# A change to a kernel

A Trainium2 kernel in Tile. Each change is traced through the code before it is run; then its result is given, and at the end why.

## The inputs

From the reference program:

~~~python
D_MODEL = 1024
BATCH = 1
SEQ = 256
DEPTH = 4
N_MIXERS = 3
NORM_EPS = 1e-6
HG_HEADS = 8
HG_DK = D_MODEL // HG_HEADS
HG_DV = D_MODEL // HG_HEADS
HG_HK = HG_HEADS * HG_DK
HG_HV = HG_HEADS * HG_DV
HG_CHUNK = 16
FOX_HEADS = 16
FOX_DH = D_MODEL // FOX_HEADS
FOX_BLOCK = 128
SSM_DI = 2 * D_MODEL
SSM_HEADDIM = 64
SSM_HEADS = SSM_DI // SSM_HEADDIM
SSM_GROUPS = 8
SSM_STATE = 128
SSM_CONV = 4
SSM_CHUNK = 64
SSM_CONV_DIM = SSM_DI + 2 * SSM_GROUPS * SSM_STATE
SSM_IN = 2 * SSM_DI + 2 * SSM_GROUPS * SSM_STATE + SSM_HEADS
PEER_HEADS = 8
PEER_NKEYS = 128
PEER_EXPERTS = PEER_NKEYS * PEER_NKEYS
PEER_DKEY = 256
PEER_HALF = PEER_DKEY // 2
PEER_TOPK = 16
PEER_TOKEN_BLOCK = 128
N_HGRN = (DEPTH + 2) // 3
N_FOX = (DEPTH + 1) // 3
N_SSM = DEPTH // 3
kernel_name = 'hgrn2_fox_ssd_peer_interleaved_trunk'
_drawn_inputs = setup_inputs
def setup_inputs(seed: int = 0) -> dict:
    key = jax.random.key(seed)
    k = jax.random.split(key, 24)
    f32 = jnp.float32
    def nrm(i, shape, scale):
        return jax.random.normal(k[i], shape, f32) * scale
    dsc = D_MODEL ** -0.5
    dt0 = jnp.exp(jax.random.uniform(k[15], (N_SSM, SSM_HEADS), f32, math.log(1e-3), math.log(1e-1)))
    return {
        'x': nrm(0, (BATCH, SEQ, D_MODEL), 1.0),
        'norm_mix': 1.0 + nrm(1, (DEPTH, D_MODEL), 0.02),
        'norm_ffn': 1.0 + nrm(2, (DEPTH, D_MODEL), 0.02),
        'norm_final': 1.0 + nrm(3, (D_MODEL,), 0.02),
        'hgrn_lb_logits': nrm(4, (DEPTH, HG_HK), 0.5),
        'hgrn_w_in': nrm(5, (N_HGRN, D_MODEL, 2 * HG_HK + 2 * HG_HV), dsc),
        'hgrn_gnorm': 1.0 + nrm(6, (N_HGRN, HG_DV), 0.02),
        'hgrn_w_out': nrm(7, (N_HGRN, HG_HV, D_MODEL), HG_HV ** -0.5),
        'fox_w_in': nrm(8, (N_FOX, D_MODEL, 3 * D_MODEL + FOX_HEADS), dsc),
        'fox_b_f': jax.random.uniform(k[9], (N_FOX, FOX_HEADS), f32, 1.0, 6.0),
        'fox_w_out': nrm(10, (N_FOX, D_MODEL, D_MODEL), dsc),
        'ssm_w_in': nrm(11, (N_SSM, D_MODEL, SSM_IN), dsc),
        'ssm_conv_w': nrm(12, (N_SSM, SSM_CONV, SSM_CONV_DIM), SSM_CONV ** -0.5),
        'ssm_conv_b': nrm(13, (N_SSM, SSM_CONV_DIM), 0.02),
        'ssm_dt_bias': dt0 + jnp.log(-jnp.expm1(-dt0)),
        'ssm_a_log': jnp.log(jax.random.uniform(k[14], (N_SSM, SSM_HEADS), f32, 1.0, 16.0)),
        'ssm_d': 1.0 + nrm(16, (N_SSM, SSM_HEADS), 0.1),
        'ssm_gnorm': 1.0 + nrm(17, (N_SSM, SSM_DI), 0.02),
        'ssm_w_out': nrm(18, (N_SSM, SSM_DI, D_MODEL), SSM_DI ** -0.5),
        'peer_w_q': nrm(19, (DEPTH, D_MODEL, PEER_HEADS * PEER_DKEY), dsc),
        'peer_keys': nrm(20, (DEPTH, PEER_HEADS, 2, PEER_NKEYS, PEER_HALF), PEER_HALF ** -0.5),
        'peer_u': nrm(21, (DEPTH, PEER_EXPERTS, D_MODEL), dsc),
        'peer_v': nrm(22, (DEPTH, PEER_EXPERTS, D_MODEL), 0.05),
    }
def setup_inputs(seed=0):
    import zlib
    import numpy as np
    out = dict(_drawn_inputs(seed))
    spreads = {}
    factors = {'norm_ffn': 7.294, 'norm_final': 3.001, 'hgrn_gnorm': 2.963, 'ssm_gnorm': 3.658}
    for name, (base, spread) in spreads.items():
        noise = np.random.default_rng([zlib.crc32(name.encode()), seed]).standard_normal(out[name].shape)
        drawn = base * np.exp(spread * noise) if base else spread * noise
        out[name] = __import__('jax').numpy.asarray(drawn.astype(out[name].dtype))
    for name, factor in factors.items():
        out[name] = (out[name] * factor).astype(out[name].dtype)
    return out
~~~

## The kernel

This version passes the check below. Parts that the changes do not touch are left out, as marked.

~~~python
from contextlib import ExitStack
from itertools import chain
import numpy as np
import concourse.bass as bass
import concourse.tile as tile
from concourse import mybir
from concourse._compat import with_exitstack
F32 = mybir.dt.float32
BF16 = mybir.dt.bfloat16
I32 = mybir.dt.int32
U32 = mybir.dt.uint32
U8 = mybir.dt.uint8
# ... lines 13 to 15 left out
P = 128
T = 256
D = 1024
DC = D // P
DEPTH = 4
EPS = 1e-6
UNIT = 2048
HALF = UNIT // 2
TOPK = 16
NQ = TOPK // 2
NGB = 7
NRAW = 2
STAGES = 2 * DEPTH
KIND = ("hg", "fox", "ssd", "hg")
EARLY = {"hg": (0, 2, 4, 5, 8, 12, 16, 10), "fox": (0, 4, 8, 2, 10, 6, 15), "ssd": (0, 4, 8, 6, 29, 16, 21)}
# ... lines 31 to 39 stand in the diff
CONST = {}
def _constants():
    p = np.arange(P)[:, None]
    f = np.arange(P)[None, :]
    chunk_f = f // 32
    tri = (p <= f)
    tri256 = (p <= np.arange(256)[None, :])
    mid = chunk_f * 32 + 15
# ... lines 48 to 58 left out
    parts = [
        ("rb", np.concatenate(rb, axis=1)),
        ("after", (p > f)),
        ("iota", np.broadcast_to(np.arange(TOPK)[None, :], (P, TOPK))),
# ... lines 63 to 73 left out
def _in_units(w):
# ... lines 75 to 77 left out
    return np.ascontiguousarray(a).reshape((n // 512) * (c // 4), P, UNIT)
def _out_units(w):
# ... lines 80 to 82 left out
    return np.ascontiguousarray(a).reshape((n // 512) * (c // 4), P, UNIT)
# ... lines 84 to 90 left out
UNITS = {}
def _layout(x, norm_mix, norm_ffn, norm_final, hgrn_lb_logits, hgrn_w_in, hgrn_gnorm, hgrn_w_out,
# ... lines 93 to 95 left out
    a["x"] = np.ascontiguousarray(x.reshape(2, P, D))
# ... lines 97 to 99 left out
    for j in range(2):
        a[f"hg{j}"] = np.concatenate([_in_units(cols(hgrn_w_in[j], 2, 3, 0, 1, 4, 5, 6, 7)), _out_units(hgrn_w_out[j])])
    w = fox_w_in[0]
    a["fox"] = np.concatenate([_in_units(cols(w, 4, 5, 0, 2, 1, 3)), _out_units(fox_w_out[0])])
# ... lines 104 to 110 left out
    a["keys"] = np.ascontiguousarray(peer_keys.transpose(0, 4, 1, 2, 3)).reshape(DEPTH, P, UNIT)
    a["uv"] = np.concatenate([peer_u.reshape(-1, D), peer_v.reshape(-1, D)], axis=1)
# ... lines 113 to 124 left out
    a["par"] = np.ascontiguousarray(np.concatenate([q for _, q in parts], axis=1))
# ... lines 126 to 128 left out
         _rows(ssm_a_log[0])], axis=1))
    for name in ("hg0", "fox", "ssm"):
        UNITS[name[:3].rstrip("0")] = a[name].shape[0]
    return a
@with_exitstack
def trunk(ctx: ExitStack, tc: tile.TileContext, d: dict, out: bass.AP):
    nc = tc.nc
    SB = bass.MemoryType.PSUM
# ... lines 137 to 143 stand in the diff
    ncst = sum(n for _, n in CONST.values())
    npar = sum(n for _, n in PARAMS.values())
# ... lines 146 to 152 stand in the diff
    for name, n in sizes:
        at_[name] = arena[:, o_:o_ + n]
        o_ += n
    HB = [at_["h0"], at_["h1"]]
# ... lines 157 to 163 stand in the diff
    S0 = spot[:, 0:HALF].rearrange("p (h c k) -> p h c k", h=4, c=2)
    dve = [0.0]
    class Vector:
        def __getattr__(self, name):
            def f(o, *a, **k):
                dve[0] += 0.17 + 0.00102 * max([o.free_size()] + [i.free_size() for i in a if hasattr(i, "free_size")])
                return getattr(nc.vector, name)(o, *a, **k)
            return f
# ... lines 172 to 187 left out
    after = C("after")
# ... lines 189 to 194 left out
    def mm(o, w, m, start, stop):
        pe[0] += max(0.27, 0.0017 * m.free_size())
        nc.tensor.matmul(o, w, m, start=start, stop=stop)
    def turn(o, i):
        pe[0] += 0.27
        nc.tensor.transpose(o, i, ident)
    lone = [True]
    def hidden(s):
        return HB[(s - 1) % 2 if s else 0][:, 0:D]
    def spare_of(s):
# ... lines 205 to 211 stand in the diff
            assert at[0] <= most, (kind, at[0], most)
            return mix[:, o:o + n]
        return al
    def outer(kind, t):
        at = [0 if t else MIX - len(LATE[kind]) * UNIT]
        most = len(EARLY[kind]) * UNIT if t else MIX
        def al(n):
            o = at[0]
            at[0] += n
            assert at[0] <= most, (kind, at[0], most)
            return mix[:, o:o + n]
        return al
    def place(l, i):
        kind = KIND[l]
        if i in EARLY[kind] and (l or i != EARLY[kind][7]):
            o = EARLY[kind].index(i) * UNIT
        elif i in LATE[kind]:
            o = MIX - (len(LATE[kind]) - LATE[kind].index(i)) * UNIT
        else:
            return None
        return mix[:, o:o + UNIT]
    def bank():
        return psp.tile([P, 512], F32, name="ps")
    stream = []
    places = []
    for l in range(DEPTH):
        nm = ("hg%d" % (l // 3), "fox", "ssm", "hg%d" % (l // 3))[l]
        n = UNITS[KIND[l] if KIND[l] != "ssd" else "ssm"]
        for t in range(2):
            stream += [(nm, i) for i in range(n)]
            stream += [("wq%d" % l, i) for i in range(8)]
# ... lines 243 to 250 stand in the diff
    for u in range(28, len(stream)):
        t, l, i, where = places[u]
        if where is not None and not t:
            k = KIND[l]
            token = ("early" if i in EARLY[k] else "soon" if i in SOON[k] else "next" if i in NEXT[k] else "late"), l
            if token not in asked:
                asked.add(token)
                order.append(token)
# ... lines 259 to 261 left out
    raws = {}
    pos = [0, 0]
    def loads():
        while order:
            u = order[-1]
            if u == "rest":
                nc.sync.dma_start(cst, d["const"])
                nc.sync.dma_start(par, d["par"])
            elif u == "keys":
                nc.sync.dma_start(keys, d["keys"][0].rearrange("p (g k) -> p g k", g=16))
            elif not isinstance(u, int):
                if u not in over:
                    return
            else:
                nm, i = stream[u]
                t, _, _, r = places[u]
                own = r is not None or u in homes
                if r is None and u in homes:
                    r = homes[u]
                    if any(homes.get(v) is r for v in raws):
                        return
                elif r is None and pos[0] < NRAW:
                    pos[0] += 1
                    r = rawp.tile([P, UNIT], F32, name="raw")
                elif r is None:
                    return
# ... lines 288 to 294 stand in the diff
            order.pop()
    def free(what):
        over.add(what)
        loads()
# ... lines 299 to 305 stand in the diff
            pos[0] -= not raws.pop(u)[1]
            loads()
    def project(nm, ub, names):
        for key in names:
            b = pjp.tile([P, 512], F32, name="pj")
            for c in range(DC):
                quarter(nm, lambda w: mm(b, xT[:, c], w, c == 0, c == DC - 1))
                if c == DC - 1:
                    ub[key] = b
                yield
    def out_project(nm, yT, acc):
        n = len(yT)
        for g in range(n // 4):
            for e in range(2):
                if g == 0:
                    acc.append(pjp.tile([P, 512], F32, name="pj"))
                for i in range(4 * g, 4 * g + 4):
                    quarter(nm, lambda w: mm(acc[e], yT[i], w, i == 0, i == n - 1))
                    yield
    deferred = []
    later = deferred.append
    def flush():
        fs = deferred[:]
        deferred.clear()
        for f in fs:
            f()
    def slot(*fs):
        for f in fs:
            f()
        yield
        flush()
        yield
    class Plan:
# ... lines 339 to 345 left out
        def half(self, n, gen, ahead=True):
            for _ in range(2):
# ... lines 348 to 353 left out
        def run(self, most, ahead):
            units = sorted(self.units, key=lambda u: u[0])
            units.reverse()
            for n in range(max(self.slots) + 1):
                ps, fs = self.slots.get(n, ((), ()))
                ps = list(reversed(ps))
# ... lines 360 to 362 left out
                while due(n) or ps:
                    us = ps[-1][0] if ps and not due(n) else 0.86
                    if done and done + us > most:
# ... lines 366 to 370 left out
                    if due(n):
                        units.pop()[2]()
                    else:
                        ps.pop()[1]()
                while due(n + ahead) and units[-1][1] and done + 0.86 <= most:
                    units.pop()[2]()
                    done += 0.86
                yield from slot(lambda: deferred.extend(fs))
    def turned(src, use, n=4):
        b = bank().rearrange("p (c t) -> p c t", c=4)
        for c in range(n):
            turn(b[:, c], src[:, c * P:(c + 1) * P])
        later(lambda: use(b))
    def normed(h, t, acc, row, xn, alone=False):
        st = wk2.tile([P, 4], F32, name="st")
# ... lines 386 to 389 left out
        def add(e):
            if not alone:
                tm(h[:, es[e]], acc[e], h[:, es[e]], op=OP.add)
            elif e:
                vec.tensor_copy(h[:, es[e]], acc[e])
            else:
                nc.scalar.copy(h[:, es[e]], acc[e])
        def square(e):
            act(xn[:, es[e]], src[e], AF.Square, accum_out=st[:, e:e + 1])
        def root():
            if last and t:
                act(r, st[:, 1:2], AF.Sqrt, scale=1.0 / D, bias=st[:, 3:4])
                return
            tm(r, st[:, 0:1], st[:, 1:2], op=OP.add)
            act(r, r, AF.Sqrt, scale=1.0 / D, bias=eps)
        def scale():
            vec.reciprocal(r, r)
            for e in range(2):
                if last and t and e:
                    act(xn[:, es[e]], row[:, es[e]], AF.Copy, scale=r)
                elif last and t:
                    vec.tensor_scalar(xn[:, es[e]], row[:, es[e]], r, None, op0=OP.mult)
                elif last:
# ... lines 413 to 417 left out
        def weighed(q, b):
            c = slice(4 * q, 4 * q + 4)
            tm(xT[:, c], b, weights[:, 8 * row + 4 * q:8 * row + 4 * q + 4].unsqueeze(2).to_broadcast([P, 4, P]), op=OP.mult)
        both = [lambda e=e: square(e) for e in range(2)]
        if last and t:
            both.insert(0, lambda: act(spare, eps, AF.Sqrt))
            for e in range(2):
                both.insert(2 + 2 * e, lambda e=e: tm(row[:, es[e]], src[e], row[:, es[e]], op=OP.mult))
            both.insert(3, lambda: vec.tensor_scalar(st[:, 3:4], st[:, 0:1], 1.0 / D, EPS, op0=OP.mult, op1=OP.add))
        elif acc is not None:
            adds = [lambda e=e: add(e) for e in range(2)]
            if alone:
                yield from slot(lambda: deferred.extend(adds))
            else:
                both = [adds[0], both[0], adds[1], both[1]]
                if lone[0]:
                    both.insert(2, lambda: act(spare, eps, AF.Sqrt))
        yield from slot(lambda: deferred.extend(both))
        for f in (root, scale):
            yield from slot(lambda: later(f))
        if not last:
            yield from slot(*(lambda q=q: turned(xn[:, es[q]], lambda b: weighed(q, b)) for q in range(2)))
    def hgrn(l, t, carry):
        j = l // 3
        al = middle("hg")
        K, S = carry["xn"], al(D)
        al = outer("hg", t)
        LF, SG = al(D), al(D)
        QT = SG.rearrange("p (h t) -> p h t", h=8)
# ... lines 447 to 449 left out
        EI, QM, KM, QX, KX = (al(512).rearrange("p (h n) -> p h n", h=4) for _ in range(5))
        TM = al(512)
        AT = al(D).rearrange("p (h t) -> p h t", h=8)
        V, KD = al(D), al(D)
# ... lines 454 to 456 left out
        ms = wk2.tile([P, 2, 4], F32, name="ms")
# ... lines 458 to 460 left out
        def bounds():
# ... lines 462 to 468 left out
            vec.tensor_reduce(w[:, :, 5:6], w[:, :, 0:4], axis=AX.X, op=OP.add)
            vec.tensor_reduce(w[:, :, 6:7], w[:, :, 1:l + 1], axis=AX.X, op=OP.add)
            vec.reciprocal(w[:, :, 5:6], w[:, :, 5:6])
            tm(w[:, :, 7:8], w[:, :, 6:7], w[:, :, 5:6], op=OP.mult)
            for q in range(2):
                b = bank()
                for k in range(4):
                    mm(b[:, k * P:(k + 1) * P], w[:, q * 4 + k, 7:8].to_broadcast([P, P]), ident, True, True)
                nc.scalar.copy(LB[:, sl[q]], b)
# ... lines 478 to 480 left out
        def forget(g):
            act(K[:, sl[g]], ub.pop("f%d" % g), AF.Sigmoid)
        def bounded(g):
            if j:
                tm(K[:, sl[g]], K[:, sl[g]], OMLB[:, sl[g]], op=OP.mult)
                tm(K[:, sl[g]], K[:, sl[g]], LB[:, sl[g]], op=OP.add)
        def logs():
            act(LF, K, AF.Ln)
        def inputs():
            vec.tensor_scalar(K, K, -1.0, 1.0, op0=OP.mult, op1=OP.add)
        def decay_to_end(g):
            b = bank()
            mm(b, after, LF[:, sl[g]], True, True)
            later(lambda: act(KD[:, sl[g]], b, AF.Exp))
        def decayed(g):
            tm(KD[:, sl[g]], KD[:, sl[g]], K[:, sl[g]], op=OP.mult)
        def queries(g):
            act(TM, ub.pop("q%d" % g), AF.Copy, scale=float(P) ** -0.5)
        def queries_turn(g):
            turned(TM, lambda b: nc.scalar.copy(QT[:, 4 * g:4 * g + 4], b))
        def values(g):
            nc.scalar.copy(V[:, sl[g]], ub.pop("v%d" % g))
        def exponents(q, k):
            o = 0 if t else P
            b = bank()
            mm(b[:, o:], LF[:, (4 * q + k) * P:(4 * q + k + 1) * P], rb[:, o:], True, True)
            later(lambda: act(E4[:, k, o:], b[:, o:], AF.Exp))
            later(lambda: act(EI[:, k], b[:, P:2 * P], AF.Exp, scale=-1.0))
# ... lines 509 to 516 left out
        def queries_factors(q):
            qt = QT[:, q * 4:q * 4 + 4]
# ... lines 519 to 525 left out
        def intra(q):
            ba = bank().rearrange("p (h n) -> p h n", h=4)
            for k in range(4):
                mm(ba[:, k], KM[:, k], QM[:, k], True, True)
                for i, c in ((0, 0), (1, 2)):
                    mm(ba[c * 32:c * 32 + 32, k, c * 32 + 32:c * 32 + 64], KX[:, k, i * 32:i * 32 + 32],
                       QX[:, k, i * 32:i * 32 + 32], True, True)
                mm(ba[0:64, k, 64:128], KX[:, k, 64:128], QX[:, k, 64:128], True, True)
            later(lambda: vec.copy_predicated(AT[:, q * 4:q * 4 + 4], trimask[:, None, :].to_broadcast([P, 4, P]), ba))
        def state(q):
            b = bank()
            for k in range(4):
                hs = slice((q * 4 + k) * P, (q * 4 + k + 1) * P)
                mm(b[:, k * P:(k + 1) * P], KD[:, hs], V[:, hs], True, True)
            later(lambda: nc.scalar.copy(S[:, q * 4:q * 4 + 4], b.rearrange("p (h v) -> p h v", h=4)))
        def heads_out(q):
            b = ob[q] = bank()
            for k in range(4):
                hh = q * 4 + k
                hs = slice(hh * P, (hh + 1) * P)
                o = b[:, k * P:(k + 1) * P]
                mm(o, AT[:, hh], V[:, hs], True, t == 0)
                if t:
                    mm(o, QE[:, hh], S[:, hh], False, True)
            later(lambda: act(TM, b, AF.Square))
        def heads_mean(q):
            vec.tensor_reduce(ms[:, q], TM.rearrange("p (h n) -> p h n", h=4), axis=AX.X, op=OP.add)
            act(ms[:, q], ms[:, q], AF.Sqrt, scale=1.0 / P, bias=eps)
        def heads_scale(q):
            vec.reciprocal(ms[:, q], ms[:, q])
            tm(Y[q].rearrange("p (h n) -> p h n", h=4), ob.pop(q).rearrange("p (h n) -> p h n", h=4),
               ms[:, q].unsqueeze(2).to_broadcast([P, 4, P]), op=OP.mult)
        def gates(g):
            sg, b = SG[:, sl[g]], ub.pop("g%d" % g)
            act(sg, b, AF.Tanh, scale=0.5)
            gate_in[g] = b
        def gated(g):
            sg = SG[:, sl[g]]
            stt(sg, sg, 1.0, gate_in.pop(g), op0=OP.add, op1=OP.mult)
# ... lines 565 to 568 left out
        nm = "hg%d" % j
        if l and not t:
            p.at(14, free, ("soon", l))
        p.halves(range(16), project(nm, ub, ["f0", "f1", "q0", "q1", "v0", "v1", "g0", "g1"]))
# ... lines 573 to 587 left out
        for q in range(2):
# ... lines 589 to 595 left out
            elif t == 0:
# ... lines 597 to 633 left out
    def small_proj(w_, bias, use, mem):
        z, *w = (mem[:, i * 32:i * 32 + 32] for i in range(4))
        wv = w_.rearrange("p (c n) -> p c n", c=DC)
        def first():
            b = bank()
            for c in range(DC):
                mm(b[:, 0:32], xT[:, c], wv[:, c], c == 0, c == DC - 1)
            later(lambda: tm(z, b[:, 0:32], PR(bias), op=OP.add))
        def steps():
            yield from log1p_exp(z, w)
# ... lines 644 to 646 left out
    def fox(l, t, carry):
        al = middle("fox")
# ... lines 649 to 651 left out
        KT, V = [al(D)], [al(D)]
        gmem = al(P)
        al = outer("fox", t)
        if t:
            V.append(al(D))
            KT.append(al(D))
        KT = [k.rearrange("p (b t) -> p b t", b=8) for k in KT]
        QT = al(8 * P).rearrange("p (b t) -> p b t", b=8)
        SC = [al(512).rearrange("p (i s) -> p i s", i=2) for _ in range(4)]
        PT = [al(512).rearrange("p (i s t) -> p i s t", i=2, s=2) for _ in range(2)]
        TM = [al(512) for _ in range(2)]
# ... lines 663 to 665 left out
        def forget(z, w):
            lf = LF[:, t]
            vec.tensor_scalar(lf, z, 0.0, -1.0, op0=OP.min, op1=OP.mult)
            stt(lf, w, 2.0, lf, op0=OP.mult, op1=OP.add)
        gate = small_proj(wf, "bf", forget, gmem)
        def values(g):
            nc.scalar.copy(V[t][:, g * 512:(g + 1) * 512], ub.pop("v%d" % g))
        def queries(g):
            act(TM[0], ub.pop("q%d" % g), AF.Copy, scale=0.125)
        def queries_turn(g):
            turned(TM[0], lambda b: nc.scalar.copy(QT[:, 4 * g:4 * g + 4], b))
        def keys_(g):
            nc.scalar.copy(TM[1], ub.pop("k%d" % g))
        def keys_turn(g):
            turned(TM[1], lambda b: nc.scalar.copy(KT[t][:, 4 * g:4 * g + 4], b))
        def scores(j):
            bs = [bank() for _ in range(2)]
            for i, b in enumerate(bs):
                hh = 2 * j + i
                if t == 0:
                    mm(b[:, 0:P], LF[:, 0, hh:hh + 1].to_broadcast([P, P]), tri, True, False)
                else:
                    mm(b[:, 0:T], LF[:, 0, hh:hh + 1].to_broadcast([P, P]), tri256, True, False)
                    mm(b[:, P:T], LF[:, 1, hh:hh + 1].to_broadcast([P, P]), tri, False, False)
            for i, b in enumerate(bs):
                ps = slice(i * 64, i * 64 + 64)
                for s in range(nk):
                    mm(b[:, s * P:(s + 1) * P], QT[ps, j], KT[s][ps, j], False, s == nk - 1)
            later(lambda: shares(j, bs))
        def shares(j, bs):
            sc = SC[j % 4][:, :, 0:nk * P]
            st = sts[j] = wk2.tile([P, 4], F32, name="fst", bufs=4)
            for i, b in enumerate(bs):
                tm(sc[:, i], b[:, 0:nk * P], neg256[:, T - nk * P:T], op=OP.add)
            vec.tensor_reduce(st[:, 0:2], sc, axis=AX.X, op=OP.max, negate=True)
            for i in range(2):
                act(sc[:, i], sc[:, i], AF.Exp, bias=st[:, i:i + 1], accum_out=st[:, 2 + i:3 + i])
        def scaled(j):
            st, sc = sts.pop(j), SC[j % 4][:, :, 0:nk * P]
            vec.reciprocal(st[:, 2:4], st[:, 2:4])
            for i in range(2):
                vec.tensor_scalar(sc[:, i], sc[:, i], st[:, 2 + i:3 + i], None, op0=OP.mult)
        def scores_turn(j):
            sc = SC[j % 4]
            b = bank().rearrange("p (i s t) -> p i s t", i=2, s=2)
            for i in range(2):
                for s in range(nk):
                    turn(b[:, i, s], sc[:, i, s * P:(s + 1) * P])
            later(lambda: nc.scalar.copy(PT[j % 2][:, :, 0:nk], b[:, :, 0:nk]))
        def out_heads(j):
            b = bank()
            for s in range(nk):
                for i in range(2):
                    hs = slice((2 * j + i) * 64, (2 * j + i + 1) * 64)
                    mm(b[i * 64:i * 64 + 64, 0:P], V[s][:, hs], PT[j % 2][:, i, s], s == 0, s == nk - 1)
            later(lambda: nc.scalar.copy(YT[:, j], b[:, 0:P]))
        p = Plan()
        p.halves(range(12), project("fox", ub, ["v0", "v1", "q0", "k0", "q1", "k1"]))
# ... lines 724 to 732 left out
        for j in range(8):
            n = 9 + j + j // 4
            p.pe(n, scores, j, us=2.5 if t else 1.05)
# ... lines 736 to 738 left out
        gen = out_project("fox", [YT[:, i] for i in range(8)], acc)
        p.halves([16, 17, 21], gen, False)
        p.halves([22], gen)
        yield from p.run(*MOST[2 * l + t])
        carry["acc"] = acc
    def ssd(l, t, carry):
        al = middle("ssd")
# ... lines 746 to 751 left out
        S = al(2 * D)
        al = outer("ssd", t)
# ... lines 754 to 756 left out
        XB = [al(512) for _ in range(2)]
# ... lines 758 to 760 left out
        LM = [al(T).rearrange("p (i s) -> p i s", i=2) for _ in range(3)]
        SM = [al(T).rearrange("p (i s) -> p i s", i=2) for _ in range(2)]
# ... lines 763 to 775 left out
        def steps(z, w):
            vec.tensor_scalar(DT, z, 0.0, None, op0=OP.max)
            stt(DT, w, 2.0, DT, op0=OP.mult, op1=OP.add)
            stt(DA, DT, -1.0, ea, op0=OP.mult, op1=OP.mult)
        gate = small_proj(wdt, "dtb", steps, RR)
        def suffix():
            b = bank()
            mm(b[:, 0:32], tri if t else after, DA, True, True)
            later(lambda: act(suf, b[:, 0:32], AF.Exp))
# ... lines 785 to 791 left out
        def evac(k):
            nc.scalar.copy(UT, ub.pop(k))
        def evac_turn(k):
            u, c = U[k % 2], slice(col(k), col(k) + 4)
            later(lambda: vec.tensor_copy(u[:, :, 0:3], HALO[:, c]))
            turned(UT, lambda b: nc.scalar.copy(u[:, :, 3:131], b))
# ... lines 798 to 804 left out
        def taps(k, half):
            u, dst = U[k % 2], block(k)
            for s in (1, 2, 3):
                for i in (2 * half, 2 * half + 1):
                    b = col(k) + i
                    stt(dst[:, i], u[:, i, 3 - s:131 - s], cw[:, b, 3 - s:4 - s], dst[:, i], op0=OP.mult, op1=OP.add)
            if half:
                act(TH, dst, AF.Tanh)
        def silu(k):
            stt(block(k), TH, 1.0, block(k), op0=OP.add, op1=OP.mult)
        def products(j):
            b = bank().rearrange("p (g s) -> p g s", g=4)
            for i in range(2):
                mm(b[:, i], BT[:, 2 * j + i], CT[:, 2 * j + i], True, True)
            later(lambda: tm(CB, b[:, 0:2], tri[:, None, :].to_broadcast([P, 2, P]), op=OP.mult))
        def steps_of(x, j, w):
            return (x.rearrange("p (h c) -> p h c", h=8), w[:, 8 * j:8 * j + 8].unsqueeze(2).to_broadcast([P, 8, 64]))
        def inputs_turn(j):
            b = bank()
# ... lines 824 to 828 left out
            later(inputs)
        def before(j):
            b = bank()
            for i in range(2):
                g = 2 * j + i
                mm(b[:, i * T:(i + 1) * T], CT[:, g], S[:, g * T:(g + 1) * T], True, True)
# ... lines 835 to 837 left out
            later(use)
        def keys_turn(j):
            b = bank().rearrange("p (g s) -> p g s", g=4)
            for i in range(2):
                turn(b[:, i], BT[:, 2 * j + i])
            later(lambda: nc.scalar.copy(BK, b[:, 0:2]))
# ... lines 844 to 846 left out
        def state(j):
            b = bank()
            for i in range(2):
                mm(b[:, i * T:(i + 1) * T], BK[:, i], XB[j % 2][:, i * T:(i + 1) * T], True, True)
            later(lambda: nc.scalar.copy(S[:, j * 512:(j + 1) * 512], b))
# ... lines 852 to 854 left out
        def decay(q):
            b = bank().rearrange("p (i s) -> p i s", i=4)
            for i in range(2):
                mm(b[:, i], SM[q % 2][:, i], tri, True, True)
            later(lambda: act(LM[q % 3], b[:, 0:2], AF.Exp))
# ... lines 860 to 862 left out
        def head_out(q):
            b = bank()
            o = (q % 4) * P
            if t:
                mm(b[:, 0:P], YB[:, o:o + P], ident, True, False)
            for i in range(2):
                mm(b[i * 64:i * 64 + 64, 0:P], XB[q // 4 % 2][:, o + i * 64:o + i * 64 + 64], LM[q % 3][:, i], t == 0, True)
            later(lambda: stt(XT[:, q], XT[:, q], sd[:, q:q + 1], b[:, 0:P], op0=OP.mult, op1=OP.add))
        def gates(g):
            b = gate_in[g] = ub.pop("z%d" % g)
            act(Z[g], b, AF.Tanh, scale=0.5)
        def gates_times(g):
            stt(Z[g], Z[g], 1.0, gate_in.pop(g), op0=OP.add, op1=OP.mult)
        def gates_turn(g):
            y = XT[:, 4 * g:4 * g + 4]
            turned(Z[g], lambda b: stt(y, y, 0.5, b, op0=OP.mult, op1=OP.mult))
            later(lambda: act(SQ, y, AF.Square))
        def group_norm(g):
            b = sums[g] = bank()[:, 0:T]
            for i in range(2):
                for k in range(2):
                    mm(b[:, i * P:(i + 1) * P], C("mean128").to_broadcast([P, P]), SQ[:, 2 * i + k], k == 0, k == 1)
        def group_root(g):
            act(RR, sums.pop(g), AF.Sqrt, scale=0.5, bias=eps)
# ... lines 887 to 892 left out
        ins = [n for n in range(11) for _ in range(2)] + [11, 12, 13, 14, 15, 16, 17, 17, 18, 18]
# ... lines 894 to 922 left out
        for q, n in enumerate(heads):
# ... lines 924 to 931 left out
        for j, n in enumerate([24, 26, 29, 31]):
            p.pe(n, gates_turn, j)
            p.pe(n + 1, group_norm, j)
            p.at(n + 1, group_root, j)
            p.at(n + 2, group_scale, j)
        gen2 = out_project("ssm", [XT[:, i] for i in range(16)], acc)
        for n in range(62, 78):
            p.half(n // 2, gen2, False)
        yield from p.run(*MOST[2 * l + t])
# ... lines 941 to 947 stand in the diff
        QB = spare_of(s)[:, 0:512]
        QT = spare_of(s)[:, 512:D].rearrange("p (g t) -> p g t", g=4)
        def evac(g):
            nc.scalar.copy(QB, ub.pop(g))
        due = []
        def turns(g):
# ... lines 954 to 974 stand in the diff
                for c in range(2 * hh, 2 * hh + 2):
                    o = slice(c * P, c * P + P)
                    for k in range(DC):
# ... lines 978 to 988 stand in the diff
            yield from alone()
        p = Plan()
        gs = range(0 if s else 1, 4)
        p.halves(range(2 * len(gs)), project("wq%d" % l, ub, gs))
        for i, g in enumerate(gs):
            p.at(2 * i + 1, evac, g)
            p.pe(2 * i + 2, turns, g)
            p.pe(2 * i + 3, score, g, us=1.05)
        for n, _ in enumerate(p.run(*MOST[s])):
# ... lines 998 to 1000 left out
    def top16(chains):
        for k in range(2):
            r = slice(8 * k, 8 * k + 8)
            for dv, di, src in chains:
                vec.max(dv[:, r], src)
            yield
            for dv, di, src in chains:
                vec.max_index(di[:, r], dv[:, r], src)
            yield
            if k == 0:
                for dv, di, src in chains:
# ... lines 1012 to 1019 stand in the diff
            return
        yield from top16([(sv[:, c], si[:, c], raw(s, hh)[:, c]) for c in range(2)])
        vec.tensor_copy(sf, si)
        over_tops.add((s, hh))
    def route(s, hh):
        l = s // 2
# ... lines 1026 to 1038 stand in the diff
        igv = ig.rearrange("p c (q j) -> p c q j", j=2)
        places = [(slice(j * 64, j * 64 + 64), g, slice(g * 64, g * 64 + 64), j) for g in range(2) for j in range(2)]
        def sums(n):
            o = cs[:, 0:n, 0:n] if n == TOPK else cs.rearrange("p a b -> p (a b)")[:, 0:n * n].rearrange("p (a b) -> p a b", a=n)
            tm(o, sv[:, 0, 0:n].unsqueeze(2).to_broadcast([P, n, n]), sv[:, 1, 0:n][:, None, :].to_broadcast([P, n, n]),
               op=OP.add)
            return o.rearrange("p a b -> p (a b)")
        def parts(k, bits):
            vec.tensor_scalar(ab[:, 0, k], ti[:, k], bits, None, op0=OP.logical_shift_right)
            vec.tensor_scalar(ab[:, 1, k], ti[:, k], 2 ** bits - 1, None, op0=OP.bitwise_and)
            vec.tensor_copy(af[:, :, k], ab[:, :, k])
        def chosen(k, n):
            w = k.stop - k.start
            e = eq[:, :, 0:w, 0:n]
            tm(e, C("iota")[:, None, None, 0:n].to_broadcast([P, 2, w, n]), af[:, :, k].unsqueeze(3).to_broadcast([P, 2, w, n]),
               op=OP.is_equal)
            yield
            tm(e, e, sf[:, :, None, 0:n].to_broadcast([P, 2, w, n]), op=OP.mult)
            yield
            vec.tensor_reduce(af[:, :, k], e, axis=AX.X, op=OP.add)
            vec.tensor_scalar(ig[:, 0, k], af[:, 0, k], float(P), float(l * P * P), op0=OP.mult, op1=OP.add)
            tm(ig[:, 0, k], ig[:, 0, k], af[:, 1, k], op=OP.add)
# ... lines 1061 to 1067 stand in the diff
                vec.max_index(di[:, a], dv[:, a], src)
            few = sums(8)
            vec.tensor_copy(sf[:, :, a], si[:, :, a])
            vec.max(ts[:, a], few)
            vec.max_index(ti[:, a], ts[:, a], few)
            parts(a, 3)
            yield from chosen(a, 8)
            for o, g, i, j in places:
                vec.tensor_copy(ix[o, g, 0:4], igv[i, 0, 0:4, j])
            got[s, hh] = ix, gs, 4
            yield
            for dv, di, src in sides:
                vec.match_replace(src, dv[:, a], src, -3.0e38)
            for dv, di, src in sides:
# ... lines 1082 to 1087 stand in the diff
            vec.max(ts[:, b], many)
            vec.max_index(ti[:, b], ts[:, b], many)
            vec.tensor_scalar(m, ts[:, 0:1], -1.0, None, op0=OP.mult)
            act(ig[:, 1], ts, AF.Exp, bias=m, accum_out=z)
            parts(b, 4)
            yield from chosen(b, TOPK)
            for o, g, i, j in places:
                vec.tensor_copy(ix[o, g, 4:8], igv[i, 0, 4:8, j])
            vec.reciprocal(r, z)
            vec.tensor_scalar(ig[:, 1], ig[:, 1], r, None, op0=OP.mult)
            for o, g, i, j in places:
                vec.tensor_copy(gs[o, g, 1], igv[i, 1, :, j])
        else:
            every = sums(TOPK)
            yield
            yield from top16([(ts, ti, every)])
            parts(slice(0, TOPK), 4)
# ... lines 1105 to 1107 left out
            yield from chosen(slice(0, TOPK), TOPK)
            vec.reciprocal(r, z)
            vec.tensor_scalar(ig[:, 1], ig[:, 1], r, None, op0=OP.mult)
            yield
            for o, g, i, j in places:
                vec.tensor_copy(gs[o, g], igv[i, :, :, j])
            vec.tensor_copy(ix, gs[:, :, 0])
        got[s, hh] = ix, gs, NQ
    heads = [(s, hh) for s in range(STAGES) for hh in range(8)]
    cur = [None, None]
    jobs = []
# ... lines 1119 to 1130 stand in the diff
        while n > 0 and (cur[0] or jobs):
            if cur[0] is None:
                f, s, hh = jobs[-1]
                if f is tops_of and (s, hh) not in scored or f is route and routed[0] >= limit:
                    return
                jobs.pop()
                cur[0] = f(s, hh)
                cur[1] = f
            if next(cur[0], cur) is cur:
                cur[0] = None
                routed[0] += cur[1] is route
            n -= 1
    def repeated():
# ... lines 1144 to 1150 stand in the diff
                todo.append((XR[:, g, e * 512:(e + 1) * 512], b))
        return todo
    pairs = [(s, hh, q) for s, hh in heads for q in range(NQ)]
    acts = {}
    accs = {}
    sent = [0]
    LAST = 2 * NQ * 8 * (STAGES - 1)
    END = [GB[(LAST + k) % NGB] for k in range(NGB)] + [mix[:, o:o + 2 * D] for o in range(3 * D, MIX - 2 * D + 1, 2 * D)]
# ... lines 1159 to 1161 left out
        (s, hh, q), g = pairs[n // 2], n % 2
        nc.gpsimd.indirect_dma_start(buffer(n), None, d["uv"],
                                     bass.IndirectOffsetOnAxis(ap=got[s, hh][0][:, g, q:q + 1], axis=0))
    def known(i):
        s, hh, _ = pairs[i]
# ... lines 1167 to 1175 left out
    def dot(i, g):
        if g == 0:
            acts[i] = wk2.tile([P, 2, 2], F32, name="dots", bufs=4)
        u = buffer(2 * i + g)[:, 0:D]
        stt(u, u, 1.0, XR[:, g], op0=OP.mult, op1=OP.mult, accum_out=acts[i][:, 0, g:g + 1])
    def warm(n, b, x):
        for _ in range(n):
            nc.tensor.matmul(b, x[:, 0:P], x[:, 0:512], start=True, stop=True)
    def begin(s):
        accs[s] = [accp.tile([P, 512], F32, name="acc") for _ in range(2)]
# ... lines 1186 to 1188 left out
    def gated_diagonals(i):
        s, hh, q = pairs[i]
        dg = diags[i] = wk2.tile([P, 2, 64], F32, name="dg", bufs=3)
        for g in range(2):
            act(dg[:, g], m64, AF.Copy, scale=got[s, hh][1][:, g, 1, q:q + 1])
    def spread(i):
        s, hh, q = pairs[i]
        a = acts.pop(i)
# ... lines 1197 to 1199 left out
        dg = diags.pop(i)
# ... lines 1201 to 1204 left out
        if i == len(pairs) - 1:
            warm(3, bank(), cst)
        for e in range(2):
            for g in range(2):
                v = buffer(2 * i + g)[:, D + e * 512:D + (e + 1) * 512]
# ... lines 1210 to 1213 left out
    mixers = {"hg": hgrn, "fox": fox, "ssd": ssd}
    def ready(s, acc):
        l, t = s // 2, s % 2
        h, xn = hidden(s), spare_of(s)[:, 0:D]
        carry = {"xn": xn}
        if not t and KIND[l] != "hg":
            al = middle(KIND[l])
            for name, n in {"fox": (("wf", T), ("wide", 2 * T)), "ssd": (("wdt", T), ("taps", 192))}[KIND[l]]:
                nc.sync.dma_start(al(n), d[name])
        yield from normed(h, t, acc, l, xn, alone=True)
        if s and t == 0:
            nc.sync.dma_start(keys, d["keys"][l].rearrange("p (g k) -> p g k", g=16))
        yield from mixers[KIND[l]](l, t, carry)
        if t and l + 1 < DEPTH:
            free(("early", l + 1))
        elif l and not t:
            free(("late", l))
        norm = normed(h, t, carry["acc"], DEPTH + l, xn)
        if lone[0]:
            for _ in range(2):
# ... lines 1234 to 1240 left out
            for _ in range(5):
                yield next(norm)
            deferred.extend(copies)
        yield from norm
        yield from queries(s)
        if t and l + 1 < DEPTH:
            free(("next", l + 1))
    def side(s):
        if s + 1 < STAGES:
            yield from ready(s + 1, accs.pop(s - 1) if s else None)
        else:
            nc.sync.dma_start(mix[:, 0:D], d["last"].to_broadcast([P, D]))
            yield from normed(hidden(s + 1), 0, accs.pop(s - 1), mix[:, 0:D], mix[:, D:2 * D], alone=True)
# ... lines 1254 to 1261 left out
    for _ in range(2):
        next(first)
    loads()
    for _ in range(6):
        next(first)
    nc.vector.tensor_copy(trimask, tri)
    tm(m64, ident[:, 0:64], ident[:, 64:P], op=OP.add)
    while (0, 0) not in scored:
# ... lines 1270 to 1273 left out
    for o, b in repeated():
        nc.scalar.copy(o, b)
# ... lines 1276 to 1279 left out
    while (0, 1) not in scored:
        next(first)
    next(first)
    for s in range(STAGES):
        work = side(s) if s else chain(first, side(0))
        state = {"open": False, "done": False, "pe": 0.0, "dve": 0.0, "cost": 0.0, "slot": 0}
        def products_(force=False):
            state["slot"] += 1
            if state["done"] or not (force or state["cost"] < SIDE[s] * state["slot"] / SPAN):
# ... lines 1289 to 1301 left out
        for i in range(64 * s, 64 * s + 64):
# ... lines 1303 to 1305 left out
            if end:
                for o, b in x[:2]:
                    nc.scalar.copy(o, b)
            elif new:
# ... lines 1310 to 1313 left out
            if end:
                (_, b), (o, c) = x[2:]
                nc.scalar.copy(x[2][0], b)
# ... lines 1317 to 1334 left out
        for _ in work:
            pass
    for _ in normed(None, 1, accs.pop(STAGES - 1), mix[:, 0:D], mix[:, 2 * D:3 * D]):
        pass
def kernel(**inputs):
    import concourse.bacc as bacc
    from concourse.bass_utils import run_bass_kernel_spmd
    arrays = _layout(**{k: np.asarray(v) for k, v in inputs.items()})
    nc = bacc.Bacc("TRN2", target_bir_lowering=False, num_devices=1, dynamic_dma_scratch_size=2048)
    aps = {k: nc.dram_tensor("in_" + k, a.shape, mybir.dt.from_np(a.dtype), kind="ExternalInput").ap()
           for k, a in arrays.items()}
    out = nc.dram_tensor("out_0", (T, D), F32, kind="ExternalOutput").ap()
# ... lines 1347 to 1349 left out
    return r.results[0]["out_0"].reshape(1, T, D)
~~~

## The check

Each version is built for the chip and then run in the instruction-level simulator with its race detector on. The run must end, and the outputs must be finite and agree with the reference within bounds. A version can fail by a data race, a semaphore race, a deadlock, NaN or inf, wrong values, a read of memory that it has not written, or a refusal by the build. The simulator fills memory that was never written with NaN and refuses most reads of bytes that still belong to an earlier tile. Tile gives a tile its slot at its first write; tiles of one tag take their slots in the order in which the code first writes them, while other ready work may be reordered; a deadlock over slots is found when the kernel is built. The race detector takes semaphore waits and drains, with what follows from them, as order. Queue order serves between TensorE's matmuls and transposes, except in the row-tile case below; on another engine it does not order a compute instruction's write after an earlier compute instruction's read, whatever the distance. It also counts as data races, when nothing orders them, two engines on one PSUM bank and 32-partition quadrant, reads included; two matmuls from different row tiles of one tiling mode into one bank and quadrant; and two Pool instructions in which different Q7 cores both read or both write the same 16 partitions, the cores being counted from each operand's start partition. A wait on an engine's compute instruction covers its earlier compute instructions. Most reads of SBUF or PSUM bytes last written under another tensor's name are refused, padding included.

## Change 1, to the kernel above

~~~diff
--- before.py
+++ after.py
@@ -31,9 +31,10 @@
 LATE = {"hg": (25, 19, 21, 23, 27), "fox": (17, 19, 21, 12, 14), "ssd": (33, 35, 37, 39, 26)}
 SOON = {"hg": (19, 21), "fox": (), "ssd": ()}
 NEXT = {"hg": (), "fox": (12, 14), "ssd": (26,)}
+TORN = {"hg": 26, "fox": 22, "ssd": 36}
 MIDDLE = {"hg": D, "fox": 64 + 2 * D + P + T + 2 * T, "ssd": 64 + 192 + 32 + 2 * D + 96 + T + T}
 TURN = 8 * 131
-MIX = max((len(EARLY[k]) + len(LATE[k])) * UNIT + MIDDLE[k] for k in MIDDLE)
+MIX = max((len(EARLY[k]) + len(LATE[k])) * UNIT + HALF + MIDDLE[k] for k in MIDDLE)
 SIDE = (100, 100, 100, 100, 100, 100, 100, 1.8)
 SPAN = 56
 MOST = ((3.6, 2), (3.5, 2), (2.8, 2), (3.4, 2), (99, 0), (99, 0), (2.8, 2), (2.8, 2))
@@ -137,7 +138,8 @@
     cpool = ctx.enter_context(tc.tile_pool(name="c", bufs=1))
     rawp = ctx.enter_context(tc.tile_pool(name="raw", bufs=NRAW))
     wk2 = ctx.enter_context(tc.tile_pool(name="wk2", bufs=2))
-    psp = ctx.enter_context(tc.tile_pool(name="ps", bufs=4, space=SB))
+    psp = ctx.enter_context(tc.tile_pool(name="ps", bufs=3, space=SB))
+    scp = ctx.enter_context(tc.tile_pool(name="sc", bufs=1, space=SB))
     pjp = ctx.enter_context(tc.tile_pool(name="pj", bufs=2, space=SB))
     accp = ctx.enter_context(tc.tile_pool(name="acc", bufs=2, space=SB))
     ctx.enter_context(tc.manual_schedule())
@@ -146,7 +148,7 @@
     cst = cpool.tile([P, ncst], F32, name="cst")
     par = cpool.tile([P, npar], F32, name="par")
     fst = cpool.tile([P, P + 8 * 2 * DEPTH], F32, name="fst")
-    sizes = (("h0", TURN), ("h1", TURN), ("xT", D), ("XR", 2 * D), ("keys", UNIT), ("SS", 1024), ("mix", MIX),
+    sizes = (("h0", TURN), ("h1", TURN), ("xT", D), ("XR", 2 * D), ("keys", UNIT), ("mix", MIX),
              ("gb", NGB * 2 * D))
     arena = cpool.tile([P, sum(n for _, n in sizes)], F32, name="arena")
     at_, o_ = {}, 0
@@ -157,7 +159,6 @@
     xT = at_["xT"].rearrange("p (c t) -> p c t", c=DC)
     XR = at_["XR"].rearrange("p (g n) -> p g n", g=2)
     keys = at_["keys"].rearrange("p (g k) -> p g k", g=16)
-    SS = at_["SS"].rearrange("p (h c k) -> p h c k", h=4, c=2)
     GB = [at_["gb"][:, i * 2 * D:(i + 1) * 2 * D] for i in range(NGB)]
     mix = at_["mix"]
     spot = mix[:, 7 * UNIT:8 * UNIT]
@@ -205,7 +206,7 @@
         return HB[s % 2 if s else 1]
     def middle(kind):
         at = [len(EARLY[kind]) * UNIT]
-        most = MIX - len(LATE[kind]) * UNIT
+        most = MIX - len(LATE[kind]) * UNIT - HALF
         def al(n):
             o = at[0]
             at[0] += n
@@ -243,8 +244,13 @@
             places += [(t, l, i, place(l, i)) for i in range(n + 8)]
     homes = {1: GB[0], 3: GB[1], 6: GB[2], 7: GB[3], 9: GB[5], 10: GB[6], 11: GB[0], 13: at_["XR"], 17: GB[1],
              18: GB[2], 20: GB[3], 22: GB[6]}
-    split = [EARLY["hg"][7], UNITS["hg"] + 8 + EARLY["hg"][7]]
-    rest = spot[:, HALF:UNIT]
+    split = {}
+    for u, (t, l, i, _) in enumerate(places):
+        o = MIX - len(LATE[KIND[l]]) * UNIT
+        if i == TORN[KIND[l]]:
+            split[u] = mix[:, o - HALF:o]
+        elif not l and i == EARLY["hg"][7]:
+            split[u] = spot[:, HALF:UNIT]
     order = [0, 1, 2, "rest", 3, 4, 5, 6, 7, 8, 9, 10, 11, 12, 13, 14, 15, 16, 17, 18, 20, 22, "keys", "factors", 19, 21,
              24, "heads", 23, 25, "states", 26, 27]
     asked = {("early", 0), ("soon", 0), ("late", 0), ("next", 0)}
@@ -288,7 +294,7 @@
                 if u in split:
                     nc.sync.dma_start(r[:, 0:HALF], d[nm][i][:, 0:HALF])
                     if not t:
-                        nc.sync.dma_start(rest, d[nm][i][:, HALF:UNIT])
+                        nc.sync.dma_start(split[u], d[nm][i][:, HALF:UNIT])
                 elif not t or places[u][3] is None:
                     nc.sync.dma_start(r, d[nm][i])
                 raws[u] = r, own
@@ -299,7 +305,7 @@
     def quarter(nm, use):
         u, k = divmod(pos[1], 4)
         assert stream[u][0] == nm, (stream[u], nm)
-        w = rest[:, (k - 2) * 512:(k - 1) * 512] if u in split and k > 1 else raws[u][0][:, k * 512:(k + 1) * 512]
+        w = split[u][:, (k - 2) * 512:(k - 1) * 512] if u in split and k > 1 else raws[u][0][:, k * 512:(k + 1) * 512]
         use(w)
         pos[1] += 1
         if k == 3:
@@ -941,7 +947,10 @@
         carry["acc"] = acc
     scored, got, routed, tops, over_tops = set(), {}, [0], {}, set()
     def raw(s, hh):
-        return (S0 if s == 0 and hh > 3 else SS)[:, hh % 4]
+        return S0[:, hh % 4] if s == 0 and hh > 3 else marks[s, hh // 2][:, hh % 2]
+    marks = {}
+    def scores(s, g):
+        marks[s, g] = scp.tile([P, 512], F32, name="sc").rearrange("p (h c k) -> p h c k", h=2, c=2)
     def queries(s):
         l = s // 2
         ub = {}
@@ -954,21 +963,27 @@
             turned(QB, lambda b: nc.scalar.copy(QT, b))
             due.append(g)
         def free_for(g):
-            r, h = (s - 1, 2 * g + 4) if g < 2 else (s, 2 * g - 4)
-            return not s or all((r, h + i) in over_tops for i in range(2))
+            r, h = (s, 2 * g - 2) if g else (s - 1, 6)
+            return not s and g > 1 or all((r, h + i) in over_tops for i in range(2))
         def score(g):
             assert free_for(g), (s, g)
             due.clear()
+            if s or g < 2:
+                scores(s, g)
+                for i in range(4):
+                    mm(marks[s, g][:, i // 2, i % 2], QT[:, i], keys[:, 4 * g + i], True, True)
+                scored.update((s, 2 * g + i) for i in range(2))
+                return
             b = bank()
             for i in range(4):
                 mm(b[:, i * P:(i + 1) * P], QT[:, i], keys[:, 4 * g + i], True, True)
             def use():
-                to = SS if s or g < 2 else S0
-                nc.scalar.copy(to[:, 2 * (g % 2):2 * (g % 2) + 2], b.rearrange("p (h c k) -> p h c k", h=2, c=2))
+                nc.scalar.copy(S0[:, 2 * (g % 2):2 * (g % 2) + 2], b.rearrange("p (h c k) -> p h c k", h=2, c=2))
                 scored.update((s, 2 * g + i) for i in range(2))
             later(use)
         def alone():
             b = pjp.tile([P, 512], F32, name="pj")
+            scores(s, 0)
             ws = [raws[pos[1] // 4 + i][0].rearrange("p (k n) -> p k n", k=4) for i in range(2)]
             for hh in range(2):
                 e = slice(hh * 256, hh * 256 + 256)
@@ -978,11 +993,10 @@
                         mm(b[:, o], ws[k // 4][:, k % 4, o], xT[:, k], k == 0, k == DC - 1)
                 yield from slot(lambda: later(lambda: nc.scalar.copy(
                     QT[:, 2 * hh:2 * hh + 2], b[:, e].rearrange("p (c t) -> p c t", c=2))))
-                sb = bank()
                 for i in range(2):
-                    mm(sb[:, i * P:(i + 1) * P], QT[:, 2 * hh + i], keys[:, 2 * hh + i], True, True)
-                yield from slot(lambda: later(lambda: nc.scalar.copy(SS[:, hh], sb[:, 0:256].rearrange("p (c k) -> p c k", c=2))))
+                    mm(raw(s, hh)[:, i], QT[:, 2 * hh + i], keys[:, 2 * hh + i], True, True)
                 scored.add((s, hh))
+                yield
             for _ in range(8):
                 quarter("wq%d" % l, lambda w: None)
         if not s:
@@ -1012,8 +1026,8 @@
                     vec.match_replace(src, dv[:, r], src, -3.0e38)
                 yield
     def tops_of(s, hh):
-        sv = wk2.tile([P, 2, TOPK], F32, name="sv", bufs=4)
-        sf = wk2.tile([P, 2, TOPK], F32, name="sf", bufs=4)
+        sv = wk2.tile([P, 2, TOPK], F32, name="sv", bufs=6)
+        sf = wk2.tile([P, 2, TOPK], BF16, name="sf", bufs=6)
         si = wk2.tile([P, 2, TOPK], U32, name="si", bufs=1)
         tops[s, hh] = sv, sf, si
         if (s, hh) == (0, 0):
@@ -1026,13 +1040,13 @@
         sv, sf, si = tops.pop((s, hh))
         ts = wk2.tile([P, TOPK], F32, name="ts", bufs=1)
         ti = wk2.tile([P, TOPK], U32, name="ti", bufs=1)
-        ab = wk2.tile([P, 2, TOPK], U32, name="ab", bufs=1)
         af = wk2.tile([P, 2, TOPK], F32, name="af", bufs=1)
         cs = wk2.tile([P, TOPK * TOPK], F32, name="cs", bufs=1)
         eq = cs.bitcast(BF16).rearrange("p (c k j) -> p c k j", c=2, k=TOPK)
         cs = cs.rearrange("p (a b) -> p a b", a=TOPK)
         ix = wk2.tile([P, 2, NQ], I32, name="ix", bufs=4)
         gs = wk2.tile([P, 2, 2, NQ], F32, name="gs", bufs=4)
+        ab = gs.bitcast(U32).rearrange("p a b q -> p a (b q)")
         gt = wk2.tile([P, 4], F32, name="gt")
         ig = wk2.tile([P, 2, TOPK], F32, name="ig", bufs=1)
         m, z, r = (gt[:, i:i + 1] for i in range(3))
@@ -1061,7 +1075,7 @@
             yield
         if (s, hh) == (0, 0):
             a, b = slice(0, 8), slice(8, 16)
-            sides = [(sv[:, c], si[:, c], SS[:, hh, c]) for c in range(2)]
+            sides = [(sv[:, c], si[:, c], raw(s, hh)[:, c]) for c in range(2)]
             for dv, di, src in sides:
                 vec.max(dv[:, a], src)
             for dv, di, src in sides:
@@ -1082,6 +1096,7 @@
                 vec.max(dv[:, b], src)
             for dv, di, src in sides:
                 vec.max_index(di[:, b], dv[:, b], src)
+            over_tops.add((s, hh))
             vec.tensor_copy(sf[:, :, b], si[:, :, b])
             many = sums(TOPK)
             vec.match_replace(many, ts[:, a], many, -3.0e38)
@@ -1119,12 +1134,12 @@
     for s_ in range(STAGES):
         todo = [(f, s_, hh) for hh in range(8) for f in (tops_of, route)]
         if s_:
-            fs = [tops_of] * 4 + [route] * 4
-            hs = [0, 1, 2, 3, 0, 1, 2, 3]
+            fs = [tops_of] * 6 + [route] * 6
+            hs = [0, 1, 2, 3, 4, 5] * 2
             if KIND[s_ // 2] != "ssd":
-                fs.insert(2, fs.pop(4))
-                hs.insert(2, hs.pop(4))
-            todo[0:8] = [(f, s_, hh) for f, hh in zip(fs, hs)]
+                fs.insert(2, fs.pop(6))
+                hs.insert(2, hs.pop(6))
+            todo[0:12] = [(f, s_, hh) for f, hh in zip(fs, hs)]
         jobs += todo
     jobs.reverse()
     def route_steps(n, limit):
@@ -1144,7 +1159,7 @@
         todo = []
         for g in range(2):
             for e in range(2):
-                b = bank()
+                b = bank() if g + e < 2 else pjp.tile([P, 512], F32, name="pj")
                 for c in range(4):
                     for j in range(2):
                         mm(b[j * 64:j * 64 + 64, c * P:(c + 1) * P], xT[:, 4 * e + c, g * 64:g * 64 + 64], ident, True, True)
~~~

### Trace

1. The diff, in order:
 - `TORN` is added. `MIX` grows by `HALF`.
 - `psp` goes from 4 to 3 banks, and `scp` is added with 1 bank.
 - `SS` leaves the arena.
 - `middle` stops `HALF` earlier.
 - `split` becomes a map from unit to the home of its second half.
 - `loads` and `quarter` use `split[u]`.
 - `raw`, `marks` and `scores` put scores in tag `sc`.
 - `free_for`, `score` and `alone` write scores directly by matmul.
 - `sv` and `sf` get 6 buffers, and `sf` becomes BF16.
 - `ab` becomes a bitcast view of `gs`.
 - Route (0,0) reads `raw` and adds itself to `over_tops`.
 - The job order runs six `tops_of` first.
 - `repeated` takes its fourth tile from `pj`.

2. PSUM space. The pools hold ps 3 + sc 1 + pj 2 + acc 2 = 8 banks. An `sc` tile is [P, 512] fp32, 2 KiB, one bank. It fits exactly.

3. SBUF space.
 - `MIX` before: hg 13*2048+1024 = 27648. After: hg 28672, fox 24576+1024+3008 = 28608, ssd 24576+1024+2944 = 28544. So `MIX` is 28672, up 1024 words.
 - `SS` gave back 1024 words, so the arena keeps its size.
 - `sv` gains 2*128 = 256 B. `sf` goes from 4*128 = 512 B to 6*64 = 384 B. `ab` gives back 128 B. The sum is 256-128-128 = 0 B, so the total is unchanged.

4. Where do torn halves live, and does anything else write there?
 - Every `LATE` has five entries, so o = 28672-10240 = 18432 and the half is [17408, 18432) for all layers.
 - `middle("hg")` covers 16384 to 17408. fox ends at 14336+3008 = 17344 and ssd at 14336+2944 = 17280.
 - `outer` with t=0 starts at 18432. With t=1 it ends at 16384 or 14336.
 - The range is private until `END`, whose starts 3072+2048k still give 12 buffers (25600 ≤ 26624, 27648 is not). `END` overlaps late homes and early homes as well as this half. Tile orders gathers against emitted reads, while the emission guard is in left-out lines.

5. Torn unit trips.
 - hg has 16+4+8 = 28 units, so 26 is query unit 6. fox 22 is query unit 6 of 16+8. ssm has 24+8 units, so 36 is query unit 4.
 - None is in `EARLY` or `LATE`, so `place` returns None and `r` is a raw tile.
 - t=0 loads columns 0:1024 into `r` and 1024:2048 into `split[u]`. t=1 loads only the first half, and `quarter` with k=2,3 reads `split[u][:, 0:512]` and `[:, 512:1024]`. The second half has the same weights for both t, since both passes use the same `wq` name.
 - The next layer's t=0 write comes later in the stream than the last t=1 read.
 - Unit 10 of layer 0 keeps `spot[:, HALF:UNIT]`. `alone` takes whole units 20 and 21, neither torn. This closes.

6. Are score reads and in-place writes legal in PSUM? `vec.max`, `max_index` and `match_replace` take `src` in PSUM and `dv` in SBUF, so one PSUM tensor input each. `match_replace` writes fp32, which the Trainium skill (PSUM page) permits to VectorE. Four matmuls with start=True into one bank clear bits, not data, and none accumulates on another's columns.

7. Could TensorE collide with VectorE in the `sc` bank? In `alone`, the matmul for head (0,1) writes the bank that route (0,0) reads and rewrites. Both name the same tensor, and Tile serializes same-bank pairs of two engines within one tensor. Later tiles go through the slot release, which covers all accessors of the old tile.

8. Slot deadlock on `sc`, 1 buffer. Writing g needs every reader of the previous pair emitted first.
 - s=0, g=1: h=0, so (0,0) and (0,1). Route (0,0) adds its entry after its last `max_index` on the sides. (0,1) adds its own in `tops_of`.
 - s=0, g=2,3: these go to `S0`, no condition.
 - s=1, g=0: (0,6),(0,7) lie in `S0`, but jobs run in order, so (0,2),(0,3) are also done.
 - s≥1, g=3: needs (s,4),(s,5).
 The assertion matches the buffer's last users. The pacing that honours it stands in the left-out lines after `p.run`.

9. Can the jobs reach (s,5) without a blocked route? For ssd the order is t0..t5, r0..r5. Otherwise `fs.insert(2, fs.pop(6))` gives t0,t1,r0,t2,t3,t4,t5,r1... Only r0 stands in front, as in the old order before t2. With `[0..5]*2`, `hs.pop(6)` is 0, so r0 pairs correctly. `todo[0:12]` replaces exactly the first six pairs.

10. Live `sv`/`sf` tiles: t0..t5 before r0 is 6, equal to bufs=6. t6 comes after r5. `si` has one buffer, copied to `sf` inside each `tops_of`. For (0,0) the route follows at once.

11. `sf` in BF16 holds indices 0..127, exact in 8 significant bits. `eq` was already BF16, and 0/1 times an index stays exact. The reduce writes fp32 `af`. No rounding arises.

12. `ab` over `gs`. `gs` has 2*2*8 = 32 words and `ab` 2*16.
 - Ordinary heads: `parts` copies `ab` to `af`. `gs[o, g]` is then fully rewritten by four `places` covering both partition halves and both g.
 - Head (0,0): `parts(a, 3)` fills `gs[:, :, 0]`, and `parts(b, 4)` fills `gs[:, :, 1]`, consumed before the final write of `gs[o, g, 1]`. The leftover integers in `gs[:, :, 0]` are read by no printed line; the gates read index 1.
 - Both views belong to one tile, and the last write precedes the gate reads.

13. `gs` is now first written at `parts`, earlier than the final copies. Head h reuses the slot of h-4, whose reader `gated_diagonals` must be emitted by then. The check is `routed[0] >= limit`, made at the start of a route, before either write point. The value of `limit` is in left-out lines. This remains an open risk, not a shown fault.

14. ps with 3 banks. Fox slots may issue `scores` (2), `scores_turn` and `out_heads` before the flush, 4 banks. The fourth matmul then waits for the first bank's consumer, on another engine and dependent only on earlier matmuls, so no cycle. `ob` holds at most 2, leaving one.

15. `repeated`: g+e<2 holds for (0,0),(0,1),(1,0), three ps banks, and (1,1) takes `pj`. At the start `alone` may hold one `pj`, leaving the second. For later stages the call, and what drains the projections before it, are in left-out lines. The scalar copies follow in order.

16. Weighing. Space, ranges, values and operands all close. The riskiest access is the matmul into the single `sc` bank, closed by `free_for` and the new `over_tops.add((s, hh))`. What remains is pacing, chiefly the earlier `gs` write of step 13. The forecast is a pass.

Verdict before the run: it passes the check (chance of passing: 77 in 100).

### Result

The version passed the check.

## Why change 1 passed

A near version deadlocked:

~~~text
DeadlockException: Deadlock detected!
Tile si_470 (needed by I-485, InstTensorScalarPtr from kernel.py::171) is waiting for a slot of tag 'si' (without tag= or offset=, a tile's tag is its name) of pool 'wk2' (bufs=1); all of that tag's slots are held by si_467.
Tile raw_711 (needed by I-712, InstDMACopy from kernel.py::299) is waiting for a slot of tag 'raw' (without tag= or offset=, a tile's tag is its name) of pool 'raw' (bufs=2); all of that tag's slots are held by raw_362, raw_419.
If the tiles on a line above must be live at the same time, raise bufs= for their tag or give some of them another tag.
  line 1362, in kernel: with tile.TileContext(nc) as tc:
~~~

From that version to this one:

~~~diff
--- before.py
+++ after.py
@@ -1041,5 +1041,4 @@
         ts = wk2.tile([P, TOPK], F32, name="ts", bufs=1)
         ti = wk2.tile([P, TOPK], U32, name="ti", bufs=1)
-        ab = wk2.tile([P, 2, TOPK], U32, name="si", bufs=1)
         af = wk2.tile([P, 2, TOPK], F32, name="af", bufs=1)
         cs = wk2.tile([P, TOPK * TOPK], F32, name="cs", bufs=1)
@@ -1048,4 +1047,5 @@
         ix = wk2.tile([P, 2, NQ], I32, name="ix", bufs=4)
         gs = wk2.tile([P, 2, 2, NQ], F32, name="gs", bufs=4)
+        ab = gs.bitcast(U32).rearrange("p a b q -> p a (b q)")
         gt = wk2.tile([P, 4], F32, name="gt")
         ig = wk2.tile([P, 2, TOPK], F32, name="ig", bufs=1)
~~~

The easiest place to break is the scratch `ab`. In route (0,0) the index tile `si` is still live when `ab` is first written. `parts(a, 3)` comes after `max_index` has filled the first half of `si`. Later `vec.max_index(di[:, b], dv[:, b], src)` and `vec.tensor_copy(sf[:, :, b], si[:, :, b])` use `si` again.

The near version allocated `ab` with `name="si", bufs=1`. Its first `tensor_scalar` in `parts`, likely I-485, therefore needed a slot held by si_467. The last uses of si_467 come later in the code on the same engine, whose written order `tc.manual_schedule()` keeps, so the slot could never be freed. The message states the rule: one slot for the tag, all held. The `raw` line is likely a consequence, since later work never frees the two raw tiles.

Here `ab = gs.bitcast(U32).rearrange("p a b q -> p a (b q)")` takes no slot of `si`. It also keeps values right. In route (0,0), `parts(b, 4)` converts the integers in `gs[:, :, 1]` to fp32 in `af` before `gs[o, g, 1]` is written, and indices go straight to `ix`. For other heads, `parts` finishes before `gs[o, g]` is fully overwritten.

On a chip. No chip run of this version is shown, and a pass in the simulator leaves that open.

The trace in hindsight. The forecast was right. Step 12 decides the place the near version broke: it follows `ab` through both `parts` calls of head (0,0) and shows that `gs` can hold it. Step 10 notes that `si` has one buffer, but does not say how long (0,0) keeps it.

The recounts agree: 8 banks, `MIX` 28672, torn half [17408, 18432), 12 mix buffers in `END`, and 256-128-128 = 0 B.

The result settles, for the check, the doubts on left-out lines: pacing against `free_for` (8), `limit` and the earlier `gs` write (13), and the emission guard for `END` (4). Steps 14 and 15 also rest partly on unprinted slot contents and calls; the pass settles the three `ps` banks and the borrowed `pj` bank there.

To carry over. When a scratch tile is moved into another tile's tag or storage, follow the host's last use on every path, the special first head included: under a one-buffer tag a host use after the scratch's first write can deadlock the build, and in shared storage each scratch read must precede the host write that replaces its bytes.
